# A change to a kernel

A Trainium2 kernel in Tile. Each change is traced through the code before it is run; then its result is given, and at the end why.

## The inputs

From the reference program:

~~~python
D_MODEL = 1024
BATCH = 1
SEQ = 256
DEPTH = 1
EPS = 1e-6
HEAD_DIM = 64
ROPE_THETA = 10000.0
NSA_HEADS = 8
NSA_KV_GROUPS = 2
NSA_GROUP = NSA_HEADS // NSA_KV_GROUPS
NSA_WIDTH = NSA_HEADS * HEAD_DIM
KV_WIDTH = NSA_KV_GROUPS * HEAD_DIM
CMP_BLOCK = 32
CMP_STRIDE = 16
CMP_HIDDEN = 128
SEL_BLOCK = 64
SEL_TOPK = 16
WINDOW = 512
Q_CHUNK = 32
FORCE_BONUS = 1000.0
HGRN_HEADS = 4
HGRN_EXPAND = 128
HGRN_HEAD_V = 128
HGRN_WIDTH = HGRN_HEADS * HGRN_EXPAND
HGRN_V_WIDTH = HGRN_HEADS * HGRN_HEAD_V
HGRN_CHUNK = 32
PEER_HEADS = 8
PEER_NKEYS = 128
PEER_NEXPERTS = PEER_NKEYS * PEER_NKEYS
PEER_QDIM = 256
PEER_TOPK = 16
PEER_TOK_CHUNK = 128
IN_SPLITS = (NSA_WIDTH, KV_WIDTH, KV_WIDTH, KV_WIDTH, KV_WIDTH, KV_WIDTH, KV_WIDTH, 3 * NSA_HEADS, HGRN_WIDTH, HGRN_WIDTH, HGRN_V_WIDTH, HGRN_V_WIDTH, 2 * D_MODEL)
IN_COLS = NSA_WIDTH + 6 * KV_WIDTH + 3 * NSA_HEADS + 2 * HGRN_WIDTH + 2 * HGRN_V_WIDTH + 2 * D_MODEL
kernel_name = 'nsa_hgrn2_peer_hybrid_block'
~~~

The reference program's inputs, by name, type and shape:

~~~text
x: float32 [1, 256, 1024]
c: float32 [1, 1024]
w_ada: float32 [1, 1024, 6144]
b_ada: float32 [1, 6144]
g_mix: float32 [1, 1024]
g_ffn: float32 [1, 1024]
w_in: float32 [1, 1024, 5400]
cmp_pos_k: float32 [1, 32, 64]
cmp_pos_v: float32 [1, 32, 64]
w_ck1: float32 [1, 2048, 128]
w_ck2: float32 [1, 128, 64]
w_cv1: float32 [1, 2048, 128]
w_cv2: float32 [1, 128, 64]
hgrn_lb_logits: float32 [2, 512]
hgrn_out_norm: float32 [1, 128]
w_branch: float32 [1, 2, 512, 1024]
w_out: float32 [1, 1024, 1024]
w_peer_q: float32 [1, 1024, 2048]
peer_sub_keys: float32 [1, 2, 8, 128, 128]
peer_u: float32 [1, 16384, 1024]
peer_v: float32 [1, 16384, 1024]
g_final: float32 [1024]
~~~

## The kernel

This version passes the check below. Parts that the changes do not touch are left out, as marked.

~~~python
from contextlib import ExitStack, nullcontext
from itertools import chain
import numpy as np
import concourse.bass as bass
import concourse.tile as tile
from concourse import mybir
from concourse._compat import with_exitstack
from concourse.masks import make_identity
F32 = mybir.dt.float32
F32R = mybir.dt.float32r
BF = mybir.dt.bfloat16
F16 = mybir.dt.float16
U32 = mybir.dt.uint32
AF = mybir.ActivationFunctionType
OP = mybir.AluOpType
AX = mybir.AxisListType
P = 128
D = 1024
T = 256
ND = D // P
NT = T // P
EPS = 1e-6
NEG = -1e30
GS = 2.0 ** 14
SPARSE = (64, 32)
NS = sum(SPARSE)
DT = T - NS
NJ = NS
RATE = 0.86
WMAX = 1024
T2K = 6
HL = 6
NG = 2
ORDER = "hafpHgpaadgeaWQaaarVrKaqarrararXrxaCacr2301NM45a8M76aM9aaMMaaMaMaaaMa"
AHEAD = dict(C=400, K=60, W=10, X=30, br=60, c=200, d=10, f=100, p=10, rn=30, split=30, x=10)
ADA_BR = [0,1,2,3]
BU = 2.1
TC = 8
HEADS = (0, 4, 1, 5, 2, 6, 3, 7)
_SMALL = {}
_o = 0
# ... lines 42 to 45 left out
NSMALL = _o
_CONST = {}
# ... lines 48 to 51 left out
NCONST = _o
NMASK = 448
def ap_of(t, offset, dims):
    return bass.AP(tensor=t.tensor, offset=t.offset + offset, ap=[list(t.ap[0])] + dims)
@with_exitstack
def hybrid_block(ctx: ExitStack, tc: tile.TileContext, A):
    nc = tc.nc
    base = ctx.enter_context(tc.tile_pool(name="base", bufs=1))
    stream = ctx.enter_context(tc.tile_pool(name="stream", bufs=4))
    psum = ctx.enter_context(tc.tile_pool(name="psum", bufs=2, space=bass.MemoryType.PSUM))
    pre = ExitStack()
    pp = pre.enter_context(tc.tile_pool(name="pre", bufs=1))
    def ahead_of(name):
        return tc.high_priority(AHEAD[name]) if name in AHEAD else nullcontext()
    def load(src):
        r = stream.tile([P, WMAX], F32, name="raw", bufs=4)
        r = r[:, :src.shape[-1]]
        nc.sync.dma_start(r, src)
        return r
    def split_into(hi, lo, src, hook=None):
        nc.scalar.copy(hi, src)
        trail = lambda: nc.vector.tensor_tensor(lo, src, hi.bitcast(F32), op=OP.subtract)
        (hook or (lambda t: t()))(trail)
    def split_raw(r, into=None, hook=None):
        n = r.shape[-1]
        if into is not None:
            split_into(into[0], into[1], r, hook)
            return into
        hi = stream.tile([P, WMAX], F32R, name="hi", tag="hl", bufs=HL)[:, :n]
        lo = stream.tile([P, WMAX], F32R, name="lo", tag="hl", bufs=HL)[:, :n]
        split_into(hi, lo, r, hook)
        return hi, lo
    def split(src):
        with ahead_of("split"):
            return split_raw(load(src))
    def mm(out, l, r, start, stop):
        nc.tensor.matmul(out, l, r, start=start, stop=stop, skip_group_check=True)
    def mm3(out, lh, ll, rh, rl, start, stop):
        mm(out, lh, rh, start, False)
        mm(out, lh, rl, False, False)
        mm(out, ll, rh, False, stop)
    def pa(name):
        return psum.tile([P, 512], F32, name=name, tag="a", bufs=2)
    def ps(name):
        return psum.tile([P, 512], F32, name=name, tag="s", bufs=2)
    def py(name):
        return psum.tile([P, 512], F32, name=name, tag="y", bufs=4)
    small = base.tile([P, NSMALL], F32, name="small")
    nc.sync.dma_start(small, A["small"])
    S = {n: small[:, o:o + w] for n, (o, w) in _SMALL.items()}
    xT = base.tile([P, ND, T], F32, name="xT")
    for b in range(2):
        nc.sync.dma_start(xT[:, 4 * b:4 * b + 4], A["x"][:, 4 * b:4 * b + 4])
    const = pp.tile([P, NCONST], F32, name="const")
    C = {n: const[:, o:o + w] for n, (o, w) in _CONST.items()}
    ident = base.tile([P, P], F32, name="ident")
    make_identity(nc, ident)
    ones = base.tile([P, P], F32, name="ones")
    nc.vector.memset(ones, 1.0)
    warm = base.tile([P, 1], F32, name="warm")
    epsc = base.tile([P, 1], F32, name="epsc")
    nc.vector.memset(epsc, EPS)
    reset = pp.tile([P, T], F32, name="reset")
    nc.vector.memset(reset, 1.0)
    nc.vector.memset(ap_of(reset, 0, [[32, 8], [1, 1]]), 0.0)
    cs = base.tile([P, ND], F32, name="cs")
    crow = base.tile([P, D], F32, name="crow")
    mod = base.tile([P, 6, ND], F32, name="mod")
    modA = base.tile([P, 2, ND], F32, name="modA")
    def ada_sum(k, j, r=None):
        if r is None:
            r = load(A["ada_t"][k, j])
        nc.vector.scalar_tensor_tensor(r, r, 1.0, crow, op0=OP.mult, op1=OP.mult, accum_out=mod[:, k, j:j + 1])
    def ada_col(k):
        for j in range(ND):
            ada_sum(k, j)
            yield
        nc.vector.tensor_tensor(mod[:, k], mod[:, k], S["b"][:, k * ND:(k + 1) * ND], op=OP.add)
        if k == 4:
            nc.vector.scalar_tensor_tensor(modA[:, 1], mod[:, k], 1.0, S["gf"], op0=OP.add, op1=OP.mult)
    def advance(it, n=1):
        for _ in range(n):
            next(it, None)
    def rsqrt_start(r, ms, sums, scale):
        nc.vector.tensor_scalar(ms, sums, scale, EPS, op0=OP.mult, op1=OP.add)
        nc.scalar.activation(r, sums, AF.Abs_reciprocal_sqrt, bias=epsc, scale=scale)
    def rsqrt_step(r, ms, t):
        nc.vector.tensor_tensor(t, r, r, op=OP.mult)
        nc.vector.scalar_tensor_tensor(t, t, -0.5, ms, op0=OP.mult, op1=OP.mult)
        nc.vector.scalar_tensor_tensor(r, t, 1.5, r, op0=OP.add, op1=OP.mult)
    def rsqrt_to(r, ms, t, sums, scale):
        rsqrt_start(r, ms, sums, scale)
        rsqrt_step(r, ms, t)
    def rsqrt(pool, sums, n, scale, name, tag, bufs):
        ms, r, t = (pool.tile([P, n], F32, name=name + k, tag=tag, bufs=bufs) for k in "mrt")
        rsqrt_to(r, ms, t, sums, scale)
        return r
    def preload(func, after=None):
        nc.scalar.activation(warm, ones[:, 0:1] if after is None else after, func)
# ... lines 151 to 159 left out
    lb = base.tile([P, 6, 4], F32, name="lbw")
# ... lines 161 to 167 left out
    xr = pp.tile([P, ND, T], F32, name="xr", tag="y8", bufs=2)
# ... lines 169 to 174 left out
    hh = base.tile([P, ND, T], F32R, name="hh", tag="H", bufs=2)
    hl = base.tile([P, ND, T], F32R, name="hlo", tag="H", bufs=2)
    bg = base.tile([P, ND], F32, name="bg")
    nc.vector.scalar_tensor_tensor(bg, S["b"][:, ND:2 * ND], 1.0, S["gm"], op0=OP.add, op1=OP.mult)
    room = [pp.tile([P, 8, 512], F32, name="wf", tag="mg"), pp.tile([P, 4, 512], F32, name="wf2", tag="y8", bufs=2)]
    room += [pp.tile([P, 2, 512], F32, name="wf3", tag="p4", bufs=3) for i in range(3)]
    room = [t[:, i] for t in room for i in range(t.shape[1])]
    of = [(pa if i < 2 else py)("col").rearrange("p (a c) -> p a c", a=2) for i in range(2 * NG)]
    def f_some(j):
        for i in range(4 * NG):
            w = room[NG * j + i // 4][:, i % 4 * P:i % 4 * P + P]
            mm(of[i // 2][:, i % 2], w, xr[:, j], j == 0 and i % 2 == 0, j == ND - 1)
    def remainder(j):
        nc.vector.tensor_tensor(hl[:, j], xr[:, j], hh[:, j].bitcast(F32), op=OP.subtract)
    for j in range(ND):
# ... lines 190 to 193 left out
        if j == 0:
            ms1, r1, t1 = (pp.tile([P, T], F32, name="r1" + k, tag="r1k", bufs=3) for k in "mrt")
# ... lines 196 to 209 left out
        if j == ND - 1:
            nc.sync.dma_start(const, A["const"])
            masks = pp.tile([P, 512], F32, name="masks", tag="t2k", bufs=T2K)
# ... lines 213 to 220 left out
    identb = pp.tile([P, P], BF, name="identb")
    nc.vector.tensor_copy(identb, ident)
    maskb = pp.tile([P, 256], BF, name="maskb")
    nc.vector.tensor_copy(maskb, masks[:, 0:256])
    maskcb = pp.tile([P, 2, 32], BF, name="maskcb")
    nc.vector.tensor_copy(maskcb.rearrange("p a b -> p (a b)"), masks[:, 256:320])
    blk = pp.tile([P, P], U32, name="blk")
    nc.vector.tensor_copy(blk, masks[:, 320:448])
    ms_.__exit__(None, None, None)
    ada = chain(ada_col(2), ada_col(4), ada_col(3))
    ada_end = ada_col(5)
    def tform(w, out, rh=None, rl=None):
        wh, wl = w
        rh, rl = (hh, hl) if rh is None else (rh, rl)
        for dt in range(ND):
            c = slice(dt * P, (dt + 1) * P)
            mm(out, wh[:, c], rh[:, dt], dt == 0, False)
            mm(out, wh[:, c], rl[:, dt], False, False)
        for dt in range(ND):
            c = slice(dt * P, (dt + 1) * P)
            mm(out, wl[:, c], rh[:, dt], False, dt == ND - 1)
    def rowform(src, n=256):
        if n == 256:
            o = pa("row").rearrange("p (a c) -> p a c", a=NT)
            out = [o[:, 0], o[:, 1]]
        else:
            o = None
            out = [pa("row")[:, :n] for tt in range(NT)]
# ... lines 249 to 263 left out
    def colpair(i):
        out = of[i] if i < len(of) else pa("col").rearrange("p (a c) -> p a c", a=2)
        if i >= len(of):
            for a in range(2):
                tform(split(A["w_col"][2 * i + a]), out[:, a])
        return out
    w4 = {}
    def big(name):
        w4[name] = pp.tile([P, 4, T], F32, name=name, tag=name)
        return w4[name]
    flat = lambda t: t.rearrange("p h t -> p (h t)")
    fl = pp.tile([P, 2, 4, T], F32, name="fl", tag="y8", bufs=2)
    f, lf = fl[:, 0], fl[:, 1]
    qd, sgh = {}, {}
    def forget():
        for i in range(2):
            nc.scalar.activation(f[:, 2 * i:2 * i + 2], of[i], AF.Sigmoid)
            for h in (2 * i, 2 * i + 1):
                nc.vector.tensor_scalar(f[:, h], f[:, h], lb[:, 1, h:h + 1], lb[:, 0, h:h + 1], op0=OP.mult,
                                        op1=OP.add)
    def rec_query(i):
        o = colpair(2 + i)
        sg = pp.tile([P, 2, T], F32, name="sg", tag="t2k", bufs=T2K)
        qd[i] = pp.tile([P, 2, T], F32, name="qd%d" % i)
        nc.scalar.activation(sg, o, AF.Sigmoid)
        nc.vector.tensor_tensor(qd[i], o, sg, op=OP.mult)
    def rec_gate(i):
        o = colpair(4 + i)
        sg = pp.tile([P, 2, T], F32, name="sg", tag="t2k", bufs=T2K)
        sgh[i] = pp.tile([P, 2, T], F32, name="sgh%d" % i)
        nc.scalar.activation(sg, o, AF.Sigmoid)
        nc.vector.scalar_tensor_tensor(sgh[i], o, S["ng"], sg, op0=OP.mult, op1=OP.mult)
    cosb = C["cos"].rearrange("p (a e) -> p a e", a=NT)
    sinb = C["sin"].rearrange("p (a e) -> p a e", a=NT)
    def rope(o, n, name):
        x = o.rearrange("p a (h e) -> p a h e", e=64)
        cb = cosb[:, :, None, :].to_broadcast([P, NT, n, 64])
        t1 = pp.tile([P, NT, n, 64], F32, name="rp1_%d" % n, tag="t2k", bufs=T2K)
        t2 = pp.tile([P, NT, n, 64], F32, name="rp2_%d" % n, tag="t2k", bufs=T2K)
        nc.vector.tensor_tensor(t1, x, cb, op=OP.mult)
        for a in range(2):
            sb = sinb[:, :, None, 32 * a:32 * a + 32].to_broadcast([P, NT, n, 32])
            nc.vector.tensor_tensor(t2[:, :, :, 32 * a:32 * a + 32], x[:, :, :, 32 - 32 * a:64 - 32 * a], sb,
                                    op=OP.mult)
        return t1, t2
    qT = {}
    def queries(i):
        o = rowform(A["w_row"][i])
        t1, t2 = rope(o, 4, "q")
        q = pp.tile([P, NT, 256], F32, name="qrot", tag="t2k", bufs=T2K)
        nc.vector.tensor_tensor(q.rearrange("p a (h e) -> p a h e", e=64), t1, t2, op=OP.add)
        pt = ps("pqT").rearrange("p (j a t) -> p j a t", j=2, a=NT)
        for j in range(2):
            for tt in range(NT):
                nc.tensor.transpose(pt[:, j, tt], q[:, tt, j * P:(j + 1) * P], ident)
        qT[i] = pp.tile([P, 2, T], F32, name="qT%d" % i)
        nc.scalar.copy(qT[i], pt.rearrange("p j a t -> p j (a t)"))
    kT = {}
    R = {}
    def k_transpose(rot, name):
        kT[name] = pp.tile([P, 2, T], F32, name="kT" + name)
        nc.gpsimd.memset(kT[name], 0.0)
        pt = ps("pk").rearrange("p (a t) -> p a t", a=4)
        for tt in range(NT):
            nc.tensor.transpose(pt[:, tt], rot[:, tt], ident)
        for g in range(2):
            gp = slice(g * 64, (g + 1) * 64)
            nc.scalar.copy(kT[name][gp, g].rearrange("p (a t) -> p a t", a=NT), pt[gp, :NT])
    def cmp_rows(dup, pos, name):
        pt = ps("pc").rearrange("p (g t) -> p g t", g=2)
# ... lines 334 to 336 left out
        r = pp.tile([P, 16, 2, 15], F32, name="R" + name, tag="t2k", bufs=T2K)
# ... lines 338 to 344 left out
        rh = pp.tile([P, 16, 30], F32R, name="Rh" + name, tag="t2b", bufs=5)
        rl = pp.tile([P, 16, 30], F32R, name="Rl" + name, tag="t2b", bufs=5)
# ... lines 347 to 349 left out
    def keys_cs():
        o = rowform(A["w_row"][2])
        t1, t2 = rope(o, 4, "k")
        dup = pp.tile([P, NT, 2, 2, 64], F32, name="dupk", tag="t2k", bufs=T2K)
        rot = pp.tile([P, NT, P], F32, name="rotk", tag="t2k", bufs=T2K)
        for tt in range(NT):
            nc.vector.tensor_tensor(dup[:, tt], t1[:, tt, 0:2, None, :].to_broadcast([P, 2, 2, 64]),
                                    t2[:, tt, 0:2, None, :].to_broadcast([P, 2, 2, 64]), op=OP.add)
        nc.vector.tensor_tensor(rot.rearrange("p a (g e) -> p a g e", g=2), t1[:, :, 2:4], t2[:, :, 2:4], op=OP.add)
        cmp_rows(dup, S["pk"], "k")
        k_transpose(rot, "s")
    def keys_w():
        o = rowform(A["w_row"][3])
        t1, t2 = rope(o[:, :, 0:P], 2, "w")
        rot = pp.tile([P, NT, P], F32, name="rotk", tag="t2k", bufs=T2K)
        nc.vector.tensor_tensor(rot.rearrange("p a (g e) -> p a g e", g=2), t1, t2, op=OP.add)
        vrow["w"] = pp.tile([P, NT, P], F32, name="vw")
        nc.scalar.copy(vrow["w"], o[:, :, P:])
        k_transpose(rot, "w")
    def values_cs():
        o = rowform(A["w_vg"], 280)
        dup = pp.tile([P, NT, 2, 2, 64], F32, name="dupv", tag="t2k", bufs=T2K)
        vrow["s"] = pp.tile([P, NT, P], F32, name="vs")
        gate[0] = pp.tile([P, NT, 24], F32, name="gate")
        for tt in range(NT):
            nc.scalar.activation(gate[0][:, tt], o[tt][:, 256:280], AF.Sigmoid)
            nc.scalar.copy(dup[:, tt], o[tt][:, 0:P].rearrange("p (g e) -> p g e", g=2)[:, :, None, :]
                           .to_broadcast([P, 2, 2, 64]))
            nc.scalar.copy(vrow["s"][:, tt], o[tt][:, P:256])
        cmp_rows(dup, S["pv"], "v")
    def rec_value(i):
        o = rowform(A["w_row"][4 + i])
        if i == 0:
            hv[0] = pp.tile([P, NT, 512], F32, name="hv", tag="hv")
        nc.scalar.copy(hv[0][:, :, 256 * i:256 * i + 256], o)
    hid = {}
    def compress(name):
        ph = ps("ph")
        rh, rl = R[name]
        for hf in range(2):
            r = load(A["w_c" + name][hf])
            for b in range(2):
                wr = r[:, b * 512:(b + 1) * 512].rearrange("p (j e) -> p j e", j=4)
                w2 = stream.tile([P, WMAX], F32R, name="w2", tag="hl", bufs=HL)[:, :1024]
# ... lines 394 to 400 left out
        hs = pp.tile([30, 256], F32, name="hs", bufs=1)
        nc.scalar.copy(hs, ph[:30, :256])
        pt = ps("pht")
        mm(pt[:, :30], hs[:, :P], ident[:30, :30], True, False)
        mm(pt[:, :30], hs[:, P:], ident[:30, :30], False, True)
        if name == "k":
            hid[name] = pp.tile([P, 2, 15], F32, name="hidk")
            nc.scalar.activation(hid[name].rearrange("p g i -> p (g i)"), pt[:, :30], AF.Gelu_apprx_tanh)
        else:
            hid[name] = pp.tile([P, 2, 4, 32], F32, name="hidv")
# ... lines 411 to 414 left out
    def compressed_k():
        kc = pp.tile([P, 2, 32], F32, name="kcT")
        nc.gpsimd.memset(kc, 0.0)
        pk = ps("pkc")
        for g in range(2):
            mm(pk[g * 64:(g + 1) * 64, :15], S["ck2"], hid["k"][:, g], True, True)
        for g in range(2):
            gp = slice(g * 64, (g + 1) * 64)
            nc.scalar.copy(kc[gp, g, :15], pk[gp, :15])
        hid["kc"] = kc
    def compressed_v():
        vz = pp.tile([P, 2, 4, 64], F32, name="vcz")
        nc.gpsimd.memset(vz, 0.0)
        pv = ps("pvc")
        for g in range(2):
            mm(pv[:, g * 64:(g + 1) * 64], hid["v"][:, g].rearrange("p r n -> p (r n)"), S["cv2"], g == 0, True)
        for r in range(4):
            s = slice(32 * r, 32 * r + 32)
            nc.vector.tensor_copy(vz[s, :, r], pv[s, :P].rearrange("p (g e) -> p g e", g=2))
        hid["vz"] = vz
    oah = pp.tile([P, 4, T], F32R, name="oah")
    oal = pp.tile([P, 4, T], F32R, name="oal")
    def softmax_gate(pS, nh, nk, prob, g24, clamp):
        st = pp.tile([P, 4, 8], F32, name="st", bufs=4)
# ... lines 439 to 454 left out
    def attend(tt, bi, br, g):
# ... lines 456 to 458 left out
        if tt not in pos_:
# ... lines 460 to 463 left out
        prob = pp.tile([P, 4, 256], F32, name="prob", tag="p4", bufs=3)
# ... lines 465 to 472 left out
        for kb in range(tt + 1):
# ... lines 474 to 476 left out
            pT = pp.tile([P, 4, P], F32, name="probT", tag="t2b", bufs=5)
# ... lines 478 to 480 left out
    def attend_cmp(tt):
# ... lines 482 to 484 left out
        prob = pp.tile([P, 8, 32], F32, name="probc", bufs=2)
# ... lines 486 to 491 left out
        pt = ps("pTc").rearrange("p (g t) -> p g t", g=4)
        for g in range(2):
            nc.tensor.transpose(pt[:, g], prob[:, 4 * g:4 * g + 4].rearrange("p h k -> p (h k)"), ident)
        pT = pp.tile([P, 2, P], F32, name="probcT", bufs=2)
# ... lines 496 to 502 left out
    AT = {}
    def decays():
        bk = pp.tile([P, 2, 4, T], F32, name="bk", tag="y8", bufs=2)
# ... lines 506 to 509 left out
        nc.scalar.activation(f, f, AF.Identity, scale=-1.0, bias=ones[:, 0:1])
# ... lines 511 to 513 left out
        nc.scalar.activation(ki, bcum, AF.Exp, scale=-1.0)
# ... lines 515 to 523 left out
    def within():
        ke, ki = rec["ke"], rec["ki"]
        rec["ker"] = ker = pp.tile([P, NT, 4, P], F32, name="ker", tag="ker")
        for tt in range(NT):
# ... lines 528 to 532 left out
            AT[tt] = pp.tile([P, 4, P], F32, name="AT", bufs=2)
# ... lines 534 to 538 left out
    ohh = pp.tile([P, 4, T], F32R, name="ohh")
    ohl = pp.tile([P, 4, T], F32R, name="ohl")
    mg = pp.tile([P, 16, T], F32, name="mg", tag="mg")
    n_merge = 0
    normed = False
    def merge(i):
        o = colpair(6 + i)
        if not normed:
            nc.scalar.copy(mg[:, 2 * i:2 * i + 2], o)
        else:
            nc.scalar.activation(mg[:, 2 * i:2 * i + 2], o, AF.Sigmoid)
    oraw = {}
    state = [None]
    def recur(c):
        tt, cc = c // 4, c % 4
# ... lines 554 to 563 left out
        if c < 7:
# ... lines 565 to 568 left out
            new = pp.tile([P, 4, P], F32, name="state", bufs=2)
# ... lines 570 to 576 left out
        if cc == 3:
            oraw[tt] = pp.tile([P, 4, P], F32, name="oraw", tag="t2b", bufs=5)
            nc.scalar.copy(oraw[tt], po)
    def recur_norm(tt):
        s = slice(tt * P, (tt + 1) * P)
        on = oraw[tt]
        sq = pp.tile([P, 512], F32, name="sqh", tag="t2k", bufs=T2K)
        nc.scalar.activation(sq, on.rearrange("p h t -> p (h t)"), AF.Square)
        pq = ps("pq")
        mm(pq, ones, sq, True, True)
        r = rsqrt(pp, pq, 512, 1.0 / P, "rh", "t2k", T2K)
        nc.vector.tensor_tensor(on, on, r.rearrange("p (h t) -> p h t", h=4), op=OP.mult)
        for i in range(2):
            nc.vector.tensor_tensor(on[:, 2 * i:2 * i + 2], on[:, 2 * i:2 * i + 2], sgh[i][:, :, s], op=OP.mult)
        split_into(ohh[:, :, s], ohl[:, :, s], on)
# ... lines 592 to 624 left out
    srcs += [A["w_pq"][j] for j in range(16)]
    n_pre = len(srcs)
    ready, ahead = [], []
    tabs = [A["u"][k] for k in range(P)] + [A["v_row"][k * P:(k + 1) * P] for k in range(P)]
    held = []
    used = [0]
    def table_ahead():
        i = len(held)
        if i >= len(tabs):
            return
        tag = "raw" if i % 5 in (0, 3) or i < 3 else "hl"
        r = stream.tile([P, WMAX], F32, name="tab", tag=tag, bufs=4 if tag == "raw" else HL)
        (nc.scalar if i >= 16 and i % 2 else nc.sync).dma_start(r, tabs[i])
        held.append(r)
    def load_ahead():
        i = len(ready) + len(ahead)
        if i < len(srcs):
            ahead.append(load(srcs[i]))
        elif len(held) < 3:
            table_ahead()
    def prefetch(hook=None):
        i = len(ready)
        if i >= len(srcs):
            if hook is not None:
                hook(lambda: None)
            return
        while len(ahead) < 1:
            load_ahead()
        ready.append(split_raw(ahead.pop(0), None, hook))
        load_ahead()
    def take():
        used[0] += 1
        return ready[used[0] - 1]
# ... lines 658 to 661 left out
    yh = pp.tile([P, ND, T], F32R, name="yh", tag="y8", bufs=2)
    yl = pp.tile([P, ND, T], F32R, name="yl", tag="y8", bufs=2)
    for cp in range(4):
        pb = []
        for br, (zh, zl) in enumerate(((oah, oal), (ohh, ohl))):
# ... lines 667 to 672 left out
            yb = pp.tile([P, 2, T], F32, name="yb%d" % br, tag="t2k", bufs=T2K)
            pb.append(yb)
            def evac(trail):
                nc.vector.tensor_tensor(yb, o, mg[:, 8 * br + 2 * cp:8 * br + 2 * cp + 2], op=OP.mult)
                if br == 1:
                    nc.vector.tensor_tensor(pb[0], pb[0], pb[1], op=OP.add)
                    nc.scalar.copy(yh[:, 2 * cp:2 * cp + 2], pb[0])
                trail()
# ... lines 681 to 685 left out
    hx = base.tile([P, ND, T + 2], F32R, name="hx", tag="H", bufs=2)
    hy = base.tile([P, ND, T + 2], F32R, name="hy", tag="H", bufs=2)
# ... lines 688 to 702 left out
    for j in range(ND):
# ... lines 704 to 711 left out
        def evac(trail):
            nc.vector.scalar_tensor_tensor(xT[:, j], o, mod[:, 2, j:j + 1], xT[:, j], op0=OP.mult, op1=OP.add)
            nc.scalar.activation(hx[:, j, :T], xT[:, j], AF.Identity, scale=A1)
            trail()
            nc.vector.scalar_tensor_tensor(hy[:, j, :T], xT[:, j], A1, hx[:, j, :T].bitcast(F32), op0=OP.mult,
                                           op1=OP.subtract)
        prefetch(evac)
        sq = pp.tile([P, T], F32, name="sq", tag="t2k", bufs=T2K)
# ... lines 720 to 722 left out
        else:
            sqn = pp.tile([P, T], F32, name="sqa", tag="t2k", bufs=T2K)
            nc.vector.tensor_tensor(sqn, sqa, sq, op=OP.add)
            sqa = sqn
        if j > 3:
            advance(ada_end)
        if j == 3:
            advance(ada, 99)
            shc = base.tile([P, ND, 2], F32, name="shc")
            nc.vector.memset(shc, 0.0)
            nc.vector.tensor_copy(shc[:, :, 0], mod[:, 3])
            nc.scalar.copy(hx[:, :, T:], shc)
            nc.vector.tensor_tensor(hy[:, :, T:], shc, hx[:, :, T:].bitcast(F32), op=OP.subtract)
    prefetch()
    o2 = pair("pq16", T + 2, hx, hy)
    mm(pss[:, :T], ones, sqa, True, True)
    prefetch()
    r2t = [base.tile([P, T], F32, name="r2%d" % i) for i in range(1)]
    r2 = r2t[0]
    t2 = [pp.tile([P, T], F32, name="r2" + k, tag="r1k", bufs=3) for k in "mt"]
    rsqrt_to(r2, t2[0], t2[1], pss[:, :T], 1.0 / D)
    pre.close()
    pe = ctx.enter_context(tc.tile_pool(name="peer", bufs=1, reuse_waits="tile"))
    GB = pe.tile([P, P * DT], F32, name="gb")
    W = GB.rearrange("p (k t) -> p k t", t=DT)
    h2 = pe.tile([P, ND, T], F32, name="h2")
    off = [P * DT - 15900]
    def sc(n, dt=F32):
        a = GB[:, off[0]:off[0] + n]
        off[0] += n
        assert off[0] <= P * DT
        return a
    keys = sc(2048)
    qp = sc(16 * T).rearrange("p (h t) -> p h t", h=16)
    mine = [None] * NT
    def own_room(tt):
        mine[tt] = [sc(n) for n in (2048, 256, 256, 128, 128, 128, 128, 256, 128, 8)]
    own_room(1)
    i1T = pe.tile([P, T], F16, name="i1T")
    i2T = pe.tile([P, T], F16, name="i2T")
    gth = pe.tile([P, T], F16, name="gth")
    gtl = pe.tile([P, T], F16, name="gtl")
    iota = pe.tile([P, P, 2], F16, name="iota")
    nc.gpsimd.iota(iota, pattern=[[1, P], [0, 2]], base=0, channel_multiplier=0, allow_small_or_imprecise_dtypes=True)
    rank = sc(64).bitcast(F16)[:, :16]
    nc.gpsimd.iota(rank, pattern=[[1, 16]], base=0, channel_multiplier=0, allow_small_or_imprecise_dtypes=True)
    bq = sc(16)
    u4, u2 = sc(128).bitcast(U32), sc(128).bitcast(U32)
    comb = sc(896).rearrange("p (h k) -> p h k", h=8)
    fp, f4, fi, ft = sc(128), sc(128), sc(128), sc(128)
    oh = sc(1024).bitcast(F16).rearrange("p (n r) -> p n r", r=16)
    own_room(0)
    own = pe.tile([P, 2, P], F32, name="own")
    pairs = pe.tile([P, 2, NJ], F32, name="pairs")
    act = pe.tile([P, 2, NJ], F32, name="act")
    hrow = [pe.tile([P, D], F32, name="hrow%d" % i) for i in range(len(SPARSE))]
    fold = [pe.tile([P, n], F32, name="fold%d" % i) for i, n in enumerate(SPARSE)]
    t_of = [T - sum(SPARSE[:i + 1]) for i in range(len(SPARSE))]
    j_of = [sum(SPARSE[:i]) for i in range(len(SPARSE) + 1)]
    group_of = [i for i, n in enumerate(SPARSE) for j in range(n)]
    def scores(tt):
        s = slice(tt * P, (tt + 1) * P)
        sco = mine[tt][0].rearrange("p (h k) -> p h k", h=16)
        for b in range(4):
            o = py("psc").rearrange("p (h k) -> p h k", h=4)
            for h in range(4):
                hp = 4 * b + h
                mm(o[:, h], qp[:, hp, s], keys[:, hp * P:(hp + 1) * P], h == 0, True)
            nc.scalar.copy(sco[:, 4 * b:4 * b + 4], o)
        return sco
    n_first = [0]
    def top16(rows):
        for v, m, i in rows:
            nc.vector.max(m[:, 0:8], v)
        for v, m, i in rows:
            nc.vector.max_index(i[:, 0:8], m[:, 0:8], v)
        for v, m, i in rows:
            nc.vector.match_replace(v, m[:, 0:8], v, -3.0e38)
        yield 1.2
        for v, m, i in rows:
            nc.vector.max(m[:, 8:16], v)
        for v, m, i in rows:
            nc.vector.max_index(i[:, 8:16], m[:, 8:16], v)
        yield 0.8
    def topk(tt, sco):
        s = slice(tt * P, (tt + 1) * P)
        _, vals, idx, top, pos, ij, ix16, sel, g, gs = mine[tt]
        vals = vals.rearrange("p (h p2 k) -> p h p2 k", h=8, p2=2)
        idx = idx.bitcast(U32).rearrange("p (h p2 k) -> p h p2 k", h=8, p2=2)
        for h in range(8):
            yield from top16([(sco[:, 2 * h + i], vals[:, h, i], idx[:, h, i]) for i in range(2)])
        nc.vector.tensor_tensor(comb[:, :, :64].rearrange("p h (i j) -> p h i j", i=4),
                                vals[:, :, 0, 0:4, None].to_broadcast([P, 8, 4, 16]),
                                vals[:, :, 1, None, :].to_broadcast([P, 8, 4, 16]), op=OP.add)
        nc.vector.tensor_tensor(comb[:, :, 64:].rearrange("p h (i j) -> p h i j", i=12),
                                vals[:, :, 0, 4:16, None].to_broadcast([P, 8, 12, 4]),
                                vals[:, :, 1, None, 0:4].to_broadcast([P, 8, 12, 4]), op=OP.add)
        top = top.rearrange("p (h k) -> p h k", h=8)
        pos = pos.bitcast(U32).rearrange("p (h k) -> p h k", h=8)
        for h in range(0, 8, 2):
            yield from top16([(comb[:, h + i], top[:, h + i], pos[:, h + i]) for i in range(2)])
        pf = pos.rearrange("p h k -> p (h k)")
        nc.vector.tensor_scalar(u4, pf, 4, None, op0=OP.logical_shift_right)
# ... lines 826 to 857 left out
        nc.vector.tensor_tensor(g, g, gs[:, :, None].to_broadcast([P, 8, 16]), op=OP.mult)
        yield 0.6
        if tt == NT - 1:
            nc.vector.scalar_tensor_tensor(own[:, 0].bitcast(U32), sel[:, 1], float(P), sel[:, 0], op0=OP.mult,
# ... lines 862 to 864 left out
            n_first[0] = 1
        yield 1.4
        pt = ps("pidx").rearrange("p (a t) -> p a t", a=4)
        nc.tensor.transpose(pt[:, 0], sel[:, 0], ident)
        nc.tensor.transpose(pt[:, 1], sel[:, 1], ident)
        nc.tensor.transpose(pt[:, 2], g.rearrange("p h k -> p (h k)"), ident)
        yield 0.0
        nc.scalar.copy(i1T[:, s], pt[:, 0])
        nc.scalar.copy(i2T[:, s], pt[:, 1])
        nc.scalar.copy(gth[:, s], pt[:, 2])
        yield 1.4
        nc.vector.tensor_tensor(gtl[:, s], pt[:, 2], gth[:, s], op=OP.subtract)
        yield 0.3
    def spread():
        for i, n in enumerate(SPARSE):
            t = t_of[i] - (T - P)
            for g in range(P // n):
                nc.gpsimd.dma_start(pairs[g * n:g * n + n, :, j_of[i]:j_of[i] + n], own[t:t + n, :, g * n:g * n + n])
    gat = []
    def room():
        if not gat:
            for i in range(2):
                g = base.tile([P, 2, D], F32, name="gat", tag="H", bufs=2)
                gat.extend((g[:, 0], g[:, 1]))
        gat.append(gat.pop(0))
        return gat[-1]
    def fetch(table, j):
        r = room()
        nc.gpsimd.indirect_dma_start(out=r, out_offset=None, in_=A[table],
                                     in_offset=bass.IndirectOffsetOnAxis(ap=pairs[:, 0, j:j + 1].bitcast(U32), axis=0))
        return r
    AHEAD_G = 3
    def sparse():
        todo = [("u_row", j) for j in range(NJ)] + [("v_row", j) for j in range(NJ)]
        came = []
        def get():
            if todo:
                what, j = todo.pop(0)
                came.append((what, j, fetch(what, j)))
        for i in range(AHEAD_G):
            get()
        while came:
            what, j, r = came.pop(0)
            if what == "u_row":
                nc.vector.scalar_tensor_tensor(r, r, 1.0, hrow[group_of[j]], op0=OP.mult, op1=OP.mult,
                                               accum_out=act[:, 0, j:j + 1])
                if j == NJ - 1:
                    nc.scalar.activation(act[:, 0], act[:, 0], AF.Gelu_apprx_tanh)
                    nc.vector.scalar_tensor_tensor(act[:, 1], act[:, 0], 1.0 / GS, pairs[:, 1], op0=OP.mult,
                                                   op1=OP.mult)
            else:
                acc = hrow[group_of[j]]
                if j in j_of:
                    nc.vector.tensor_scalar(acc, r, act[:, 1, j:j + 1], None, op0=OP.mult)
                else:
                    nc.vector.scalar_tensor_tensor(acc, r, act[:, 1, j:j + 1], acc, op0=OP.mult, op1=OP.add)
            get()
            yield 1.27
    n_gated, n_keys = [0], [0]
    def g_phase():
        n = DT // TC
        ab, po = {}, {}
        def tok(x, c, m):
            x = x[:, c * TC:(c + 1) * TC].rearrange("p (b t) -> p b t", t=2)
            return x[:, :, None, :].to_broadcast([P, TC // 2, m, 2])
        io = iota[:, None].to_broadcast([P, TC // 2, P, 2])
        for c in range(n + 2):
            if c > 1:
                kd = n_keys[0]
                for b, o in enumerate(po.pop(c - 2)):
                    g = o.rearrange("p t k -> p k t")
                    t0 = (c - 2) * TC + 4 * b
                    if kd:
                        w = W[:, :kd, t0:t0 + 4]
                        nc.vector.scalar_tensor_tensor(w, g[:, :kd], 1.0 / GS, w, op0=OP.mult, op1=OP.mult)
                    if kd < P:
                        nc.scalar.activation(W[:, kd:, t0:t0 + 4], g[:, kd:], AF.Copy, scale=1.0 / GS)
                n_gated[0] = (c - 1) * TC
                yield 0.5 + 0.005 * kd
            if c < n:
                oe = pe.tile([P, TC // 2, P, 2], F16, name="oe", bufs=1)
                nc.vector.tensor_tensor(oe, io, tok(i2T, c, P), op=OP.is_equal)
                oa = pe.tile([P, TC // 2, P, 2], F16, name="oa", bufs=2)
                nc.vector.tensor_tensor(oa, io, tok(i1T, c, P), op=OP.is_equal)
                yield 1.4
                ob = pe.tile([P, 2, TC // 2, P, 2], F16, name="ob", bufs=2)
                nc.vector.tensor_tensor(ob[:, 0], oe, tok(gth, c, P), op=OP.mult)
                nc.vector.tensor_tensor(ob[:, 1], oe, tok(gtl, c, P), op=OP.mult)
                ab[c] = (oa, ob)
                yield 1.0
            if 0 < c <= n:
                oa, ob = ab.pop(c - 1)
                po[c - 1] = []
                for b in range(TC // 4):
                    o = ps("pG").rearrange("p (t k) -> p t k", k=P)
                    po[c - 1].append(o)
                    for t in range(4):
                        for a in range(2):
                            i = 2 * b + t // 2
                            mm(o[:, t], oa[:, i, :, t % 2], ob[:, a, i, :, t % 2], a == 0, a == 1)
                yield 0.4
    late = []
    def gelu(k, o):
        while late:
            late.pop(0)()
        nd = n_gated[0]
        if nd:
            g = pe.tile([P, 2, DT], F32, name="gl", bufs=2)
            nc.scalar.activation(g[:, :, :nd], o[:, :, :nd], AF.Gelu_apprx_tanh)
            w = W[:, k:k + 2, :nd]
            late.append(lambda: nc.vector.tensor_tensor(w, g[:, :, :nd], w, op=OP.mult))
        if nd < DT:
            nc.scalar.activation(W[:, k:k + 2, nd:], o[:, :, nd:], AF.Gelu_apprx_tanh)
        n_keys[0] = k + 2
    budget = [0.0]
    def spend(it, more):
        budget[0] = min(budget[0] + more, 4.0)
        while budget[0] > 0:
            c = next(it, None)
            if c is None:
                return
            budget[0] -= c
    def query(j, o, trail):
        nc.vector.tensor_tensor(qp[:, j], o[:, :T], r2, op=OP.mult)
        trail()
        nc.scalar.copy(bq[:, j:j + 1], o[:, T:T + 1])
        nc.scalar.activation(qp[:, j], qp[:, j], AF.Identity, bias=bq[:, j:j + 1])
    query(0, o2[0], lambda: None)
    before = o2[1]
    for j in range(2, 17):
        o = before
        if j < 16:
            before = py("pq16")[:, :T + 2]
            tform(take(), before, hx, hy)
            prefetch(lambda trail: query(j - 1, o, trail))
        else:
            query(j - 1, o, lambda: None)
        if j == 4:
            nc.sync.dma_start(keys, A["keys"])
        if 2 <= j < 7:
            advance(ada_end)
        if 3 <= j < 7:
            k = 2 * (j - 3)
            nc.vector.tensor_tensor(h2[:, k:k + 2], xT[:, k:k + 2], r2[:, None, :].to_broadcast([P, 2, T]), op=OP.mult)
        if 5 <= j < 13:
            k = j - 5
            nc.scalar.activation(h2[:, k], h2[:, k], AF.Identity, scale=modA[:, 1, k:k + 1], bias=mod[:, 3, k:k + 1])
    while len(held) < 10:
        table_ahead()
    work = rows = None
    due = [0.0]
    for i, n in enumerate(SPARSE):
        nc.vector.tensor_reduce(fold[i], ident.rearrange("p (g t) -> p t g", t=n), axis=AX.X, op=OP.add)
    for k in range(P):
# ... lines 1019 to 1024 left out
        if k % 2:
            gelu(k - 1, o)
        if k == 0:
            last = scores(1)
        if k == 1:
            work = chain(topk(1, last), topk(0, scores(0)), g_phase())
            rows = sparse()
        if k in (3, 5)[:len(SPARSE)]:
            i = k // 2 - 1
            n = SPARSE[i]
            h2d = pe.tile([P, ND, P // n, n], F32, name="h2d", tag="oa", bufs=2)
            nc.scalar.copy(h2d, h2[:, :, None, t_of[i]:t_of[i] + n].to_broadcast([P, ND, P // n, n]))
        if k in (4, 6)[:len(SPARSE)]:
            for b in range(2):
                pt = ps("phr").rearrange("p (a c) -> p a c", a=4)
                for j in range(4):
                    nc.tensor.transpose(pt[:, j], h2d[:, 4 * b + j].rearrange("p a t -> p (a t)"), ident)
                nc.scalar.copy(hrow[i][:, 512 * b:512 * b + 512], pt.rearrange("p a c -> p (a c)"))
        if work is None:
            continue
        more = BU
        if n_first[0]:
            due[0] += RATE
            while due[0] >= 1:
                due[0] -= 1
                advance(rows)
                more -= 1.27
        if n_gated[0] and k % 2:
            more -= 0.45
        spend(work, more)
    advance(work, 9999)
    while late:
        late.pop(0)()
    Y = [py("Y%d" % i).rearrange("p (a t) -> p a t", a=2) for i in range(4)]
    def part(j, k, first, last):
        mm(Y[j // 2][:, j % 2, :DT], held[P + k][:, j * P:(j + 1) * P], W[:, k], first, last)
    tail = GB
    x2 = tail[:, 0:2048].rearrange("p (a t) -> p a t", a=ND)
# ... lines 1063 to 1065 left out
    st = pe.tile([P, 32], F32, name="st")
    LAST = 2
    for k in range(P - LAST):
        for j in range(ND):
            part(j, k, k == 0 and j % 2 == 0, False)
        table_ahead()
        due[0] += RATE
        while due[0] >= 1:
            due[0] -= 1
            advance(rows)
        if k == 40:
            nc.sync.dma_start(gfin, bass.AP(tensor=A["g_final"].tensor, offset=A["g_final"].offset,
                                            ap=[[0, P], [1, D]]))
            preload(AF.Abs_reciprocal_sqrt)
    advance(rows, 9999)
    for i, n in enumerate(SPARSE):
        for j in range(ND):
            mm(Y[j // 2][:, j % 2, t_of[i]:t_of[i] + n], hrow[i][:, j * P:(j + 1) * P], fold[i], False, False)
    order = (0, 2, 1, 3, 4, 6, 5, 7)
    R = {}
    def rows_of(i):
        j = order[i]
        b = j // 4
        for n in range(NT):
            if i % 4 == 0:
                R[n, b] = (pa if n == 0 else ps)("pr").rearrange("p (a c) -> p a c", a=4)
            nc.tensor.transpose(R[n, b][:, j % 4], x2[:, j, n * P:(n + 1) * P], ident)
    def sums_of(i):
        for n in range(NT):
            mm(psq[:, n:n + 1], sq[:, order[i], n * P:(n + 1) * P], ones[:, 0:1], i == 0 and n == 0, i == ND - 1)
# ... lines 1096 to 1138 left out
    for tt in range(NT):
# ... lines 1140 to 1164 left out
    rows = np.concatenate([q, kc, ks, kw, vw, hi], 1)
# ... lines 1166 to 1184 left out
def kernel(**inputs):
# ... lines 1186 to 1189 left out
    for name, a in _layout(inputs).items():
        arrays[f"in_{name}_dram"] = a
        args[name] = nc.dram_tensor(f"in_{name}_dram", a.shape, mybir.dt.from_np(a.dtype), kind="ExternalInput").ap()
    args["out"] = nc.dram_tensor("out_0_dram", (T, D), F32, kind="ExternalOutput").ap()
# ... lines 1194 to 1198 left out
~~~

## The check

Each version is built for the chip and then run in the instruction-level simulator with its race detector on. The run must end, and the outputs must be finite and agree with the reference within bounds. A version can fail by a data race, a semaphore race, a deadlock, NaN or inf, wrong values, a read of memory that it has not written, or a refusal by the build. The simulator fills memory that was never written with NaN and refuses most reads of bytes that still belong to an earlier tile. Tile gives a tile its slot at its first write; tiles of one tag take their slots in the order in which the code first writes them, while other ready work may be reordered; a deadlock over slots is found when the kernel is built.

## Change 1, to the kernel above

~~~diff
--- before.py
+++ after.py
@@ -26,7 +26,7 @@
 NS = sum(SPARSE)
 DT = T - NS
 NJ = NS
-RATE = 0.86
+RATE = 0.75
 WMAX = 1024
 T2K = 6
 HL = 6
@@ -35,6 +35,7 @@
 AHEAD = dict(C=400, K=60, W=10, X=30, br=60, c=200, d=10, f=100, p=10, rn=30, split=30, x=10)
 ADA_BR = [0,1,2,3]
 BU = 2.1
+Q_SPARE = 1.0
 TC = 8
 HEADS = (0, 4, 1, 5, 2, 6, 3, 7)
 _SMALL = {}
@@ -122,9 +123,14 @@
         if r is None:
             r = load(A["ada_t"][k, j])
         nc.vector.scalar_tensor_tensor(r, r, 1.0, crow, op0=OP.mult, op1=OP.mult, accum_out=mod[:, k, j:j + 1])
-    def ada_col(k):
+    def ada_col(k, ahead=0):
+        r = [load(A["ada_t"][k, j]) for j in range(ahead)]
+        if ahead:
+            yield
         for j in range(ND):
-            ada_sum(k, j)
+            if ahead and j + ahead < ND:
+                r.append(load(A["ada_t"][k, j + ahead]))
+            ada_sum(k, j, r[j] if ahead else None)
             yield
         nc.vector.tensor_tensor(mod[:, k], mod[:, k], S["b"][:, k * ND:(k + 1) * ND], op=OP.add)
         if k == 4:
@@ -228,7 +234,7 @@
     nc.vector.tensor_copy(blk, masks[:, 320:448])
     ms_.__exit__(None, None, None)
     ada = chain(ada_col(2), ada_col(4), ada_col(3))
-    ada_end = ada_col(5)
+    ada_end = ada_col(5, 1)
     def tform(w, out, rh=None, rl=None):
         wh, wl = w
         rh, rl = (hh, hl) if rh is None else (rh, rl)
@@ -634,7 +640,7 @@
             return
         tag = "raw" if i % 5 in (0, 3) or i < 3 else "hl"
         r = stream.tile([P, WMAX], F32, name="tab", tag=tag, bufs=4 if tag == "raw" else HL)
-        (nc.scalar if i >= 16 and i % 2 else nc.sync).dma_start(r, tabs[i])
+        (nc.scalar if i >= 16 and i % 5 == 1 else nc.sync).dma_start(r, tabs[i])
         held.append(r)
     def load_ahead():
         i = len(ready) + len(ahead)
@@ -724,7 +730,7 @@
             sqn = pp.tile([P, T], F32, name="sqa", tag="t2k", bufs=T2K)
             nc.vector.tensor_tensor(sqn, sqa, sq, op=OP.add)
             sqa = sqn
-        if j > 3:
+        if j > 2:
             advance(ada_end)
         if j == 3:
             advance(ada, 99)
@@ -758,10 +764,10 @@
     def own_room(tt):
         mine[tt] = [sc(n) for n in (2048, 256, 256, 128, 128, 128, 128, 256, 128, 8)]
     own_room(1)
-    i1T = pe.tile([P, T], F16, name="i1T")
+    n1T = pe.tile([P, T], F32, name="n1T")
     i2T = pe.tile([P, T], F16, name="i2T")
     gth = pe.tile([P, T], F16, name="gth")
-    gtl = pe.tile([P, T], F16, name="gtl")
+    gtl = pe.tile([P, T], F32, name="gtl")
     iota = pe.tile([P, P, 2], F16, name="iota")
     nc.gpsimd.iota(iota, pattern=[[1, P], [0, 2]], base=0, channel_multiplier=0, allow_small_or_imprecise_dtypes=True)
     rank = sc(64).bitcast(F16)[:, :16]
@@ -780,16 +786,17 @@
     t_of = [T - sum(SPARSE[:i + 1]) for i in range(len(SPARSE))]
     j_of = [sum(SPARSE[:i]) for i in range(len(SPARSE) + 1)]
     group_of = [i for i, n in enumerate(SPARSE) for j in range(n)]
-    def scores(tt):
+    sco = {}
+    def score(tt, hp, bank):
         s = slice(tt * P, (tt + 1) * P)
-        sco = mine[tt][0].rearrange("p (h k) -> p h k", h=16)
-        for b in range(4):
-            o = py("psc").rearrange("p (h k) -> p h k", h=4)
-            for h in range(4):
-                hp = 4 * b + h
-                mm(o[:, h], qp[:, hp, s], keys[:, hp * P:(hp + 1) * P], h == 0, True)
-            nc.scalar.copy(sco[:, 4 * b:4 * b + 4], o)
-        return sco
+        if hp == 0:
+            sco[tt] = mine[tt][0].rearrange("p (h k) -> p h k", h=16)
+        b, h = hp // 4, hp % 4
+        if h == 0:
+            sco[tt, b] = bank("psc").rearrange("p (h k) -> p h k", h=4)
+        mm(sco[tt, b][:, h], qp[:, hp, s], keys[:, hp * P:(hp + 1) * P], h == 0, True)
+        if h == 3:
+            nc.scalar.copy(sco[tt][:, 4 * b:4 * b + 4], sco[tt, b])
     n_first = [0]
     def top16(rows):
         for v, m, i in rows:
@@ -798,19 +805,20 @@
             nc.vector.max_index(i[:, 0:8], m[:, 0:8], v)
         for v, m, i in rows:
             nc.vector.match_replace(v, m[:, 0:8], v, -3.0e38)
-        yield 1.2
+        yield 2.0
         for v, m, i in rows:
             nc.vector.max(m[:, 8:16], v)
         for v, m, i in rows:
             nc.vector.max_index(i[:, 8:16], m[:, 8:16], v)
-        yield 0.8
-    def topk(tt, sco):
+        yield 1.3
+    def topk(tt):
+        sc_ = sco[tt]
         s = slice(tt * P, (tt + 1) * P)
         _, vals, idx, top, pos, ij, ix16, sel, g, gs = mine[tt]
         vals = vals.rearrange("p (h p2 k) -> p h p2 k", h=8, p2=2)
         idx = idx.bitcast(U32).rearrange("p (h p2 k) -> p h p2 k", h=8, p2=2)
         for h in range(8):
-            yield from top16([(sco[:, 2 * h + i], vals[:, h, i], idx[:, h, i]) for i in range(2)])
+            yield from top16([(sc_[:, 2 * h + i], vals[:, h, i], idx[:, h, i]) for i in range(2)])
         nc.vector.tensor_tensor(comb[:, :, :64].rearrange("p h (i j) -> p h i j", i=4),
                                 vals[:, :, 0, 0:4, None].to_broadcast([P, 8, 4, 16]),
                                 vals[:, :, 1, None, :].to_broadcast([P, 8, 4, 16]), op=OP.add)
@@ -869,7 +877,7 @@
         nc.tensor.transpose(pt[:, 1], sel[:, 1], ident)
         nc.tensor.transpose(pt[:, 2], g.rearrange("p h k -> p (h k)"), ident)
         yield 0.0
-        nc.scalar.copy(i1T[:, s], pt[:, 0])
+        nc.scalar.activation(n1T[:, s], pt[:, 0], AF.Copy, scale=-1.0)
         nc.scalar.copy(i2T[:, s], pt[:, 1])
         nc.scalar.copy(gth[:, s], pt[:, 2])
         yield 1.4
@@ -942,16 +950,23 @@
                 n_gated[0] = (c - 1) * TC
                 yield 0.5 + 0.005 * kd
             if c < n:
-                oe = pe.tile([P, TC // 2, P, 2], F16, name="oe", bufs=1)
+                oe = pe.tile([P, TC // 2, P, 2], F16, name="oe", bufs=2)
                 nc.vector.tensor_tensor(oe, io, tok(i2T, c, P), op=OP.is_equal)
-                oa = pe.tile([P, TC // 2, P, 2], F16, name="oa", bufs=2)
-                nc.vector.tensor_tensor(oa, io, tok(i1T, c, P), op=OP.is_equal)
-                yield 1.4
                 ob = pe.tile([P, 2, TC // 2, P, 2], F16, name="ob", bufs=2)
                 nc.vector.tensor_tensor(ob[:, 0], oe, tok(gth, c, P), op=OP.mult)
-                nc.vector.tensor_tensor(ob[:, 1], oe, tok(gtl, c, P), op=OP.mult)
+                yield 1.0
+                od = pe.tile([P, TC // 2, P, 2], F16, name="od", bufs=1)
+                for t in range(TC):
+                    nc.scalar.activation(od[:, t // 2, :, t % 2], iota[:, :, 0], AF.Abs,
+                                         bias=n1T[:, c * TC + t:c * TC + t + 1])
+                yield 0.4
+                oa = pe.tile([P, TC // 2, P, 2], F16, name="oa", bufs=2)
+                nc.scalar.activation(oa, od, AF.Relu, scale=-1.0, bias=ones[:, 0:1])
+                for t in range(TC):
+                    nc.scalar.activation(ob[:, 1, t // 2, :, t % 2], oe[:, t // 2, :, t % 2], AF.Copy,
+                                         scale=gtl[:, c * TC + t:c * TC + t + 1])
                 ab[c] = (oa, ob)
-                yield 1.0
+                yield 0.0
             if 0 < c <= n:
                 oa, ob = ab.pop(c - 1)
                 po[c - 1] = []
@@ -962,7 +977,7 @@
                         for a in range(2):
                             i = 2 * b + t // 2
                             mm(o[:, t], oa[:, i, :, t % 2], ob[:, a, i, :, t % 2], a == 0, a == 1)
-                yield 0.4
+                yield 0.1
     late = []
     def gelu(k, o):
         while late:
@@ -1003,6 +1018,13 @@
             nc.sync.dma_start(keys, A["keys"])
         if 2 <= j < 7:
             advance(ada_end)
+        if j > 3:
+            for hp in range(3) if j == 5 else (j - 2,) if j > 5 else ():
+                score(1, hp, ps)
+        if j == 6:
+            work = chain(topk(1), topk(0), g_phase())
+        if j > 6:
+            spend(work, Q_SPARE)
         if 3 <= j < 7:
             k = 2 * (j - 3)
             nc.vector.tensor_tensor(h2[:, k:k + 2], xT[:, k:k + 2], r2[:, None, :].to_broadcast([P, 2, T]), op=OP.mult)
@@ -1011,7 +1033,7 @@
             nc.scalar.activation(h2[:, k], h2[:, k], AF.Identity, scale=modA[:, 1, k:k + 1], bias=mod[:, 3, k:k + 1])
     while len(held) < 10:
         table_ahead()
-    work = rows = None
+    rows = sparse()
     due = [0.0]
     for i, n in enumerate(SPARSE):
         nc.vector.tensor_reduce(fold[i], ident.rearrange("p (g t) -> p t g", t=n), axis=AX.X, op=OP.add)
@@ -1025,23 +1047,20 @@
         if k % 2:
             gelu(k - 1, o)
         if k == 0:
-            last = scores(1)
-        if k == 1:
-            work = chain(topk(1, last), topk(0, scores(0)), g_phase())
-            rows = sparse()
-        if k in (3, 5)[:len(SPARSE)]:
+            score(1, 15, ps)
+        if k < 16:
+            score(0, k, py)
+        if k in (3, 5, 7)[:len(SPARSE)]:
             i = k // 2 - 1
             n = SPARSE[i]
             h2d = pe.tile([P, ND, P // n, n], F32, name="h2d", tag="oa", bufs=2)
             nc.scalar.copy(h2d, h2[:, :, None, t_of[i]:t_of[i] + n].to_broadcast([P, ND, P // n, n]))
-        if k in (4, 6)[:len(SPARSE)]:
+        if k in (4, 6, 8)[:len(SPARSE)]:
             for b in range(2):
                 pt = ps("phr").rearrange("p (a c) -> p a c", a=4)
                 for j in range(4):
                     nc.tensor.transpose(pt[:, j], h2d[:, 4 * b + j].rearrange("p a t -> p (a t)"), ident)
                 nc.scalar.copy(hrow[i][:, 512 * b:512 * b + 512], pt.rearrange("p a c -> p (a c)"))
-        if work is None:
-            continue
         more = BU
         if n_first[0]:
             due[0] += RATE
@@ -1069,7 +1088,7 @@
         for j in range(ND):
             part(j, k, k == 0 and j % 2 == 0, False)
         table_ahead()
-        due[0] += RATE
+        due[0] += 1.0
         while due[0] >= 1:
             due[0] -= 1
             advance(rows)
~~~

### Trace

1. The hunks in diff order.
- `RATE` 0.86 to 0.75 and new `Q_SPARE = 1.0`: pacing of `rows` and `work`.
- `ada_col(k, ahead)`: loads of tag "raw" (4 slots) issued one item early; `ada_end = ada_col(5, 1)`, advanced from `j > 2`.
- `table_ahead`: which queue issues a table load.
- `i1T` F16 becomes `n1T` F32; `gtl` becomes F32.
- `scores(tt)` becomes `score(tt, hp, bank)`: one matmul per call, one PSUM bank per four heads, the dictionary `sco`, and the area `mine[tt][0]` of `GB`.
- `top16` and `topk`: yield costs, and scores read from `sco[tt]`.
- `n1T` is written negated.
- `g_phase`: `oe` gets 2 buffers, new `od`, `oa` and `ob[:, 1]` made on ScalarE.
- Query loop: `score(1, hp, ps)`, `work` made at j = 6, `spend` after it.
- Main loop: `rows = sparse()` earlier, `score(1, 15, ps)`, `score(0, k, py)`, longer tuples of k, the `work is None` guard gone.
- Output loop: `due` grows by 1.0.

2. `ada_col(5, 1)`: does it finish, and does it hold too many "raw" slots? It needs one opening yield, eight yields, and a tenth advance for `mod[:, 5]` plus the bias. Advances are j = 3..7 of the loop that updates `xT` (5) and j = 2..6 of the query loop (5), ten in all. It holds one early load, then briefly two, with `ahead` holding one: three of 4 slots. The raw tables of `held` come only once `srcs` runs out, and `w_pq` gives the query loop its weights to its end; the generator has finished by j = 6. The count of advances closes both questions.

3. Table loads: the issuing engine changes from ScalarE at odd i to i % 5 == 1. Both are DMA-capable queues, and the slot tag is unchanged; Tile places the waits on each tile. No wait for data depends on the queue.

4. Space in the "peer" pool, in bytes per partition: `GB` 81920, `h2` 8192, `n1T` 1024, `i2T` 512, `gth` 512, `gtl` 1024, `iota` 512, `own` 1024, `pairs` 768, `act` 768, `hrow` 8192, `fold` 384, `oe` 4096, `oa` 8192 (sized by `h2d`), `ob` 8192, `od` 2048, `gl` 2560, `st` 128: 130048. `stream` is 10 * 4096 = 40960. The visible part of `base` is about 31.5 KB (`xT` 8192, tag H 16512, `crow` 4096, small ones). That is roughly 202500 against about 212992 usable, per the SBUF page of the Trainium skill. `small` is not fully printed, but about 10 KB is left for it.

5. `g_phase` operands. `od` is |iota - i1| by ScalarE `Abs` with bias `n1T` of shape [P, 1], F32. `oa` = Relu(1 - od) is 1 where od is 0 and 0 elsewhere, since all values are integers. This equals the old `is_equal`. `ob[:, 1]` = `oe` times `gtl` per token, with a [P, 1] F32 scale. The index t // 2, t % 2 matches `tok` and the matmul's i = 2b + t // 2. `n1T` is written by `topk` for both halves before `g_phase` in the chain. Values agree.

6. Score writes for tt = 1. The deciding lines are

`for hp in range(3) if j == 5 else (j - 2,) if j > 5 else ():` and `if h == 3: nc.scalar.copy(sco[tt][:, 4 * b:4 * b + 4], sco[tt, b])`.

By hand: j = 5 gives hp 0, 1, 2. j = 6 gives hp 4. j = 7 gives 5. j = 10 gives 8. j = 16 gives 14. At k = 0 comes hp 15. The operand `qp[:, hp]` exists each time, because iteration j runs `query(j - 1, ...)` first.

7. Is hp = 3 issued anywhere? At j = 5 the tuple is `range(3)`, which stops at 2, and at j = 6 the value is already 4. `score(1, ...)` has one other call, with 15. So hp 3 is missing for tt = 1. With it goes the only copy of bank b = 0, since that copy fires only at h = 3 of b = 0. `sco[1][:, 0:4]` is never written. The other banks copy at hp 7 (j = 9), 11 (j = 13) and 15 (k = 0).

8. Could those bytes have been written otherwise? P * DT = 20480, `off` starts at 4580, `keys` ends at 6628, `qp` at 10724, so `mine[1][0]` is columns 10724..12771 of `GB`. The four missing heads are 10724..11235. The W view covers them at k about 67 to 70, long after. `sc` areas do not overlap. `GB` is a new tile of a pool opened after `pre.close()`, so at most the bytes belong to an earlier pool's tiles.

9. When is the first read? `work` is made at j = 6. At j = 7 `spend(work, 1.0)` sets the budget to 1.0 and runs the first step of `topk(1)`: `nc.vector.max(m[:, 0:8], v)` with v = `sc_[:, 0]`, then `sc_[:, 1]`. These lie in the missing range. `match_replace(v, ..., v, ...)` then also reads them. No wait can supply a writer, because none exists.

10. Pacing of the other heads. `top16` for h = 2 begins after 6.6 units, while hp 7 is copied at j = 9 when at most 3 units were granted. h = 4 needs hp 11 (j = 13) after 13.2 units, granted only in the main loop. h = 6 needs hp 15 (k = 0) after 19.8. `topk(0)` starts after at least 39.6 + 3.7 units; by the end of k = 15 about 10 + 33.6 are granted, with `score(0, 15)` emitted before that k's `spend`. Steps in the omitted part of `topk` only add cost. These orders hold.

11. Remaining places. `score(0, k, py)` covers k = 0..15 with no gap, so tt = 0 is complete. `(3, 5, 7)[:2]` equals the old tuple. `rows = sparse()` is a generator and runs nothing until `n_first` is set. `due += 1.0` advances one row per k, and `advance(rows, 9999)` drains the rest.

12. Weighing: the build meets legal operands and enough room, and no cycle over slots appears. The certain fault is the absent hp = 3 call, which leaves four heads' scores for tokens 128..255 without a writer while VectorE reads them at j = 7. The simulator would see either never-written bytes or bytes of an earlier tile, and it should stop at that read before any NaN or wrong value reaches an output. The forecast is a read of unwritten memory.

Verdict before the run: it reads memory that it has not written, or goes out of bounds (chance of passing: 3 in 100).

### Result

The version read memory that it had not written, or went out of bounds.

~~~text
RuntimeError: Attempt to read data for sbuf tensor gb_3002 (id: 400) accessed memory that's potentially conflicting with
  - prob_1652 (line 470, id: 230)
  - prob_1759 (line 470, id: 241)
~~~

## Trying a fix

Steps 7 to 9 found this fault: gb_3002 is `GB`, read by `topk(1)` without a writer for its first four heads, and prob_1652 and prob_1759 are the earlier pool's tiles there. The repair must supply hp 3, whose call also fires the bank's copy.

~~~diff
--- before.py
+++ after.py
@@ -1020,5 +1020,5 @@
             advance(ada_end)
         if j > 3:
-            for hp in range(3) if j == 5 else (j - 2,) if j > 5 else ():
+            for hp in range(4) if j == 5 else (j - 2,) if j > 5 else ():
                 score(1, hp, ps)
         if j == 6:
~~~

At j = 5 heads 0 to 3 are scored, after `query(4, ...)`, so `qp[:, 3]` is ready, and the copy precedes the first `spend` at j = 7. Later calls give 4 to 14, then 15, so all sixteen heads have a writer. No tile or bank is added. What remains is a fault that the first one hid, for instance over PSUM slots in left-out lines; the later orders hold by step 10, so a pass is likely. Chance of passing: 90 in 100.

The patched version passed the check.

The pass confirms that head 3 was the missing piece and that no second fault was hidden behind it in the simulator; the patched version was not run on a chip. The patch cures the fault: it supplies a writer for all four heads before the first read. It gives up no overlap and no part of the change.

## Why change 1 failed

The deciding rule is the stated check: most reads of bytes that still belong to an earlier tile are refused, and VectorE's read here is one of them. That these bytes had no writer comes from the code. Before the change, `scores(tt)` issued all sixteen heads and all four copies in one nested loop, and its result was passed to `topk`, so no selection could be built before its scores.

On a chip, the code of the failing version shows top-16 selection running on leftover bytes for tokens 128 to 255, so the outputs would likely be wrong (not run).

The trace in hindsight. Step 7 decided it, and it holds; step 9 placed the first read at j = 7. Recounted and confirmed: ten advances for `ada_col(5, 1)`; 130048 bytes in the printed tiles of "peer"; columns 10724 to 11235; 39.6 + 3.7 = 43.3 units against 10 + 33.6 = 43.6. Step 12 left open whether the bytes were never written or held an earlier tile; the message settles the latter. Step 4 rested partly on the unprinted size of `small`; the failing version reached the simulator, so its space sufficed. The patched version's pass supports steps 5, 10 and 11 in the simulator only.

To carry over. When a loop is split into single calls spread over another loop, list every index issued. Where the evacuation hangs on one index of a group, check that index first, since missing it leaves the whole group unwritten.
